# A change to a kernel

A Trainium2 kernel in raw Bass. Each change is traced through the code before it is run; then its result is given, and at the end why.

## The inputs

From the reference program:

~~~python
D_MODEL = 1024
BATCH = 1
SEQ = 256
DEPTH = 2
N_A = DEPTH // 2
N_B = DEPTH - N_A
CONV_WIDTH = 31
FFN_CONV_WIDTH = 3
D_FF = 2816
N_HEADS = 8
HEAD_DIM = D_MODEL // N_HEADS
WINDOWS = (128, 512, 2048)
DILATIONS = (1, 4, 16)
N_GROUPS = len(WINDOWS)
Q_WIDTH = N_GROUPS * N_HEADS * HEAD_DIM
BLOCK = 128
EPS = 1e-6
NEG_INF = -1e30
DEPTH_2 = 1
GRID_W = 64
CTX_LEN = 256
NH_M = 4
DQK_M = D_MODEL // 8
DV_M = D_MODEL // 4
MLSTM_CHUNK = 128
NH_D = 8
DH_D = D_MODEL // 16
Q_BLOCK = 128
ROPE_BASE = 10000.0
N_EXPERTS = 32
TOP_K = 4
D_FF_2 = D_MODEL
SWIGLU_LIMIT = 7.0
SWIGLU_ALPHA = 1.702
EXPERT_BLOCK = 128
NORM_EPS = 1e-6
SPLIT_SIZES = (NH_M * DQK_M, NH_M * DQK_M, NH_M * DV_M, 4 * NH_M, NH_M * DV_M,
               NH_D * 2 * DH_D, NH_D * 2 * DH_D, NH_D * 2 * DH_D, D_MODEL, D_MODEL)
IN_COLS = sum(SPLIT_SIZES)
_drawn_inputs = setup_inputs
def setup_inputs(seed=0):
    out = dict(first_inputs(seed))
    for name, value in second_inputs(seed + 1).items():
        if name != "x":
            out[name + "_2"] = value
    return out
def setup_inputs(seed=0):
    import zlib
    import numpy as np
    out = dict(_drawn_inputs(seed))
    spreads = {}
    factors = {'ffn_post_g': 3.363,
     'cm_b_in': 4.267,
     'cm_ln_b': 4.022,
     'kv_norm_g': 3.891,
     'ffn_dw_b': 4.194,
     'ctx_2': 2.962,
     'ada_b_2': 4.351,
     'norm1_g_2': 8.0,
     'norm2_g_2': 8.0,
     'mlstm_gate_b_2': 2.883,
     'mlstm_norm_g_2': 121.211,
     'diff_lambda_2': 8.0,
     'diff_norm_g_2': 40.819,
     'router_b_2': 36.247,
     'exp_b1_2': 38.282,
     'exp_b2_2': 200.0,
     'final_norm_g_2': 26.968}
    for name, (base, spread) in spreads.items():
        noise = np.random.default_rng([zlib.crc32(name.encode()), seed]).standard_normal(out[name].shape)
        drawn = base * np.exp(spread * noise) if base else spread * noise
        out[name] = jnp.asarray(drawn.astype(out[name].dtype))
    for name, factor in factors.items():
        out[name] = (out[name] * factor).astype(out[name].dtype)
    return out
~~~

## The kernel

This version passes the check below. Parts that the changes do not touch are left out, as marked.

~~~python
from contextlib import ExitStack
import numpy as np
import concourse.bass as bass
from concourse import mybir
P = 128
T = 256
D = 1024
KT = D // P
D_FF = 2816
FT = D_FF // P
TAPS = 31
GROUPS = 3
HEADS = 8
EXPERTS = 32
TOP_K = 4
CAP = 64
PAIRS = EXPERTS // 2
SLAB = 2048
RING = 5
EXPERT_RING = 8
STEPS = 12
# ... lines 22 to 27 left out
WORK = 4
# ... lines 29 to 49 left out
FIRST_UNIT, SLABS_OF, UNITS_OF = {}, {}, {}
# ... lines 51 to 85 left out
Q_ORDER = [4 * g + pair for pair in range(4) for g in range(GROUPS)]
# ... lines 87 to 92 left out
def constants():
# ... lines 94 to 113 left out
    parts = []
# ... lines 115 to 123 left out
class Steps:
    def __init__(self, eng, sem):
        self.eng, self.sem, self.n, self.base = eng, sem, 0, 0
# ... lines 127 to 130 left out
    def ended(self, upto=None):
        self.eng.wait_ge(self.sem, self.base + (self.n if upto is None else upto))
# ... lines 133 to 135 left out
def build(nc, d_x, d_ctx, d_par, d_con, d_mmask, d_rows, d_gatew, d_routerw, d_b1, d_b2, d_cond, d_dense, d_experts, d_out):
    ctx = ExitStack()
    with ctx:
# ... lines 139 to 151 left out
        def before(name):
            return shared.get(name, (name, 0))[1]
        def sem(name):
            name = shared.get(name, (name, 0))[0]
            if name not in sems:
                sems[name] = ctx.enter_context(nc.semaphore(name))
            return sems[name]
        def sb(name, n, parts=P):
# ... lines 160 to 162 left out
        X = sb("X", KT * T)[:, :].rearrange("p (c t) -> p c t", c=KT)
# ... lines 164 to 168 left out
        small = sb("small", 512)
        banks = [ctx.enter_context(nc.psum_tensor(f"bank{i}", [P, 512], F32)) for i in range(8)]
# ... lines 171 to 180 left out
        H = tiles(area(0, 2048), KT)
        SQ = tiles(area(2048, 2048), KT)
        RS = area(4096, 512)
        TMP = area(4608, 1024)
        NB = 5632
        PADW = TAPS - 1 + T
        G = tiles(area(NB, KT * PADW), KT)
# ... lines 188 to 210 left out
        UC = HM = tiles(area(NB + 9216, 2048), KT)
# ... lines 212 to 235 left out
        ACTT = tiles(area(1024, 1024), 8)
# ... lines 237 to 242 left out
        YE = area(NB + 9216, 1024)
# ... lines 244 to 260 left out
        EPS_COL = small[:, 120:121]
        EPS_D = small[:, 96:97]
        EPS_M = small[:, 97:98]
        RCOL = small[:, 98:100]
        NDIAG = YE[:, 0:T]
        ONE_COL = small[:, 122:123]
        GS1 = tiles(small[:, 128:144], 8)
        GS2 = small[:, 144:152]
        LAM = small[:, 152:160]
        LW = small[:, 160:288]
        DMX, DNM, DDEN, DREC = ([small[:, 288 + 8 * i + 4 * b:292 + 8 * i + 4 * b] for b in range(2)] for i in range(4))
        GW = small[:, 320:448].rearrange("p (k n) -> p k n", k=KT)
        def slab(g):
            return ring[:, (g % RING) * SLAB:(g % RING + 1) * SLAB]
        def slot_of(j):
            return j % EXPERT_RING if j < EXPERT_RING else (j - 1) % EXPERT_RING
        def expert_slot(j):
            return SLOTS[slot_of(j)]
        def slot_sem(j):
            return sem(f"slot{slot_of(j)}")
        def ring_step(j):
            return (j - 1) % EXPERT_RING + EXPERT_RING + 1
        def slab_loaded(eng, g):
            eng.wait_ge(sem(f"slab{g % RING}"), 16 * (g // RING + 1))
        def unit_ready(eng, u):
            eng.wait_ge(sem(f"unit{u % UNIT_BANKS}"), u // UNIT_BANKS + 1)
        def unit_half(eng, u, halves):
            eng.wait_ge(sem(f"read{u % UNIT_BANKS}"), 2 * (u // UNIT_BANKS) + halves)
# ... lines 289 to 293 left out
        def units_read(eng, name):
            last = FIRST_UNIT[name] + UNITS_OF[name]
            for u in range(last - UNIT_BANKS, last):
                unit_half(eng, u, 2)
# ... lines 298 to 301 left out
        def slab_used(eng, g):
            name, i = LOADS[g]
            if name == "ada":
                eng.wait_ge(sem("ada_done"), ada_products(i + 1))
            elif name == "gb":
                eng.wait_ge(sem("gb_done"), 2 * i + 2)
            elif name == "mk":
                unit_ready(eng, FIRST_UNIT[name] + 2 + i)
            elif UNITS_OF[name]:
                unit_ready(eng, FIRST_UNIT[name] + ((i + 1) * UNITS_OF[name] - 1) // SLABS_OF[name])
            else:
                eng.wait_ge(sem(name + "_slab"), before(name + "_slab") + i + 1)
        def extra_passes(eng):
            eng.wait_ge(sem("extra"), 1)
            return eng.value_load(NEXT[0:1, 0:1], min_val=0, max_val=3)
        def load_passes(eng, body):
            with eng.Fori(1, PAIRS // 2) as m:
                for odd in range(2):
                    body(m * 2, odd)
            extra = extra_passes(eng)
            with eng.If(extra > 0):
                with eng.Fori(PAIRS // 2, (extra + 1) * (PAIRS // 2)) as m:
                    for odd in range(2):
# ... lines 325 to 339 stand in the diff
        second = []
        for half in range(2):
            for i in range(2):
                second.append((FIRST_UNIT["mk"] + 2 * half + i, [MK[:, 2 * i + j, half * T:(half + 1) * T] for j in range(2)]))
        for name, to in (("mq", MQ), ("mv", MV), ("dq", DQ), ("dk", DK), ("dv", DV)):
            for i in range(SLABS_OF[name]):
                if name in ("mq", "dq"):
                    second.append((FIRST_UNIT[name] + i, [to[:, 2 * i + j, :] for j in range(2)]))
                    continue
                for half in range(2):
                    if name == "dk":
                        dst = [to[:, 2 * i + j, half * T:(half + 1) * T] for j in range(2)]
                    else:
                        dst = [to[:, 2 * half + j, i * T:(i + 1) * T] for j in range(2)]
                    second.append((FIRST_UNIT[name] + 2 * i + half, dst))
        def kvq(i, j):
            return K_T[:, 2 * i + j, :] if i < 12 else V_T[:, j, (i - 12) * T:(i - 11) * T]
        def q_tiles(i):
            at = Q_ORDER[i]
            return Q_T[:, 2 * at:2 * at + 2, :]
# ... lines 360 to 362 left out
            return banks[WORK + c // 2][:, (c % 2) * T:(c % 2 + 1) * T]
        block = ctx.enter_context(nc.Block())
        @block.sync
        def _(sp):
            sp.dma_start(X, d_x).then_inc(sem("x_in"), 16)
# ... lines 368 to 374 stand in the diff
            for g in range(DENSE_SLABS):
                if g == 1:
                    sp.dma_start(con[:, 0:first], d_con[:, 0:first]).then_inc(sem("con_in"), 16)
                    sp.dma_start(par[:, gains:NPAR], d_par[:, gains:NPAR]).then_inc(sem("par_in"), 16)
                if g == 2:
                    sp.dma_start(con[:, first:NCON], d_con[:, first:NCON]).then_inc(sem("tables_in"), 16)
                    sp.dma_start(rows[:, :], d_rows).then_inc(sem("rows_in"), 16)
                    sp.dma_start(GW, d_gatew).then_inc(sem("gatew_in"), 16)
                if g == RING - 1:
                    sp.dma_start(CSR, tiles(d_cond, 2)).then_inc(sem("cond_in"), 16)
                if g == SLAB_AT["ffn1_in", 1]:
                    sp.wait_ge(sem("att_out"), HEADS)
                    sp.dma_start(CT, d_ctx).then_inc(sem("ctx_in"), 16)
                if g == SLAB_AT["dk", 0]:
                    sp.wait_ge(sem("n9_sum"), before("n9_sum") + 1)
                    sp.dma_start(MMASK, tiles(d_mmask, 4)).then_inc(sem("mmask_in"), 16)
                if g == SLAB_AT["dv", 1]:
                    units_read(sp, "dq")
                    turn_halves("q_turned", TURNED[0], DQ)
                if g == SLAB_AT["go", 1]:
                    units_read(sp, "dk")
                    turn_halves("k_turned", TURNED[1], DK[:, :, T:2 * T])
                if g == SLAB_AT["wb", 1]:
                    sp.wait_ge(sem("d_pv"), HEADS)
                    first_load(0)
                    first_load(1)
                if g == SLAB_AT["wo", 0]:
                    sp.wait_ge(sem("b_out"), KT)
                    first_load(2)
                    sp.wait_ge(sem("do_root"), 4)
                    units_read(sp, "wa")
                    first_load(3)
                    sp.dma_start(RW, d_routerw).then_inc(sem("routerw_in"), 16)
                if g == SLAB_AT["wo", 2]:
                    sp.wait_ge(sem("ye"), 1)
                    sp.dma_start(YE[0:EXPERTS, :], d_b2).then_inc(sem("b2_in"), 16)
                if g >= RING:
                    slab_used(sp, g - RING)
                sp.dma_start(slab(g), d_dense[g]).then_inc(sem(f"slab{g % RING}"), 16)
            def expert_used(n, j):
                if j < 8:
                    sp.wait_ge(sem("up"), n * 8 + (j + 1))
                else:
                    sp.wait_ge(sem("down"), n * 4 + (4 + j - 8 + 1))
            unit_ready(sp, FIRST_UNIT["wb"] + 3)
            sp.wait_ge(sem("ye"), 1)
            sp.dma_start(B1, d_b1).then_inc(sem("b1_in"), 16)
            for e in range(2):
                sp.dma_start(LATE[e], d_experts[EXPERT_RING][:, e * SLAB:(e + 1) * SLAB]).then_inc(sem("late_in"), 16)
            units_read(sp, "wb")
            first_load(4)
            for j, held in ((5, (2, 3)), (6, (4,)), (7, (0, 1))):
                sp.wait_ge(sem("a_out"), KT)
                for g in range(DENSE_SLABS - RING, DENSE_SLABS):
                    if g % RING in held:
                        slab_used(sp, g)
                first_load(j)
            for j in range(EXPERT_RING + 1, 2 * STEPS):
                back = j - EXPERT_RING - (j <= 2 * EXPERT_RING)
                expert_used(back // STEPS, back % STEPS)
                first_load(j)
            def body(p, odd):
                for j in range(STEPS * odd, STEPS * odd + STEPS):
                    if j < EXPERT_RING:
                        back = j + 2 * STEPS - EXPERT_RING
                        expert_used(p - 2 + back // STEPS, back % STEPS)
                    else:
# ... lines 442 to 448 stand in the diff
                sp.dma_start(d_out[:, c:c + 2, :], H[:, c:c + 2, :]).then_inc(sem("out_done"), 16)
            sp.wait_ge(sem("out_done"), 64)
        @block.tensor
        def _(pe):
            def keep_busy(u, count):
                for _ in range(count):
                    nc.tensor.matmul(half_of(u, 1), ident, C("ident", T), start=True, stop=True)
            def product(u, g, src, token_major=False, wait_chunk=None, busy=0):
# ... lines 457 to 460 left out
                if wait_chunk:
                    keep_busy(u, busy)
                    for k in range(KT):
                        wait_chunk(k)
                        for j in range(2):
                            ins = nc.tensor.matmul(half_of(u, j), w[:, k, j * P:(j + 1) * P], src[:, k, :],
                                                   start=(k == 0 and j == 0), stop=(k == KT - 1), skip_group_check=True)
                    ins.then_inc(sem(f"unit{u % UNIT_BANKS}"), 1)
                    return
                for j in range(2):
                    for k in range(KT):
                        o = ubank(u)[:, j * T:(j + 1) * T]
                        if token_major:
                            ins = nc.tensor.matmul(o, src[:, k, j * P:(j + 1) * P], w[:, k, :],
                                                   start=(k == 0), stop=(k == KT - 1))
                        else:
                            ins = nc.tensor.matmul(o, w[:, k, j * P:(j + 1) * P], src[:, k, :],
                                                   start=(k == 0), stop=(k == KT - 1))
                ins.then_inc(sem(f"unit{u % UNIT_BANKS}"), 1)
            def stage(name, src, ready=None, token_major=False, first=0, count=None, busy=0):
                n = SLABS_OF[name] if count is None else count
                for i in range(first, first + n):
                    wait = (lambda k: pe.wait_ge(sem(ready), before(ready) + k + 1)) if ready and i == first else None
                    product(FIRST_UNIT[name] + i, SLAB_AT[name, i], src, token_major, wait, busy)
# ... lines 485 to 504 left out
            def stat(name, half, mat, sq=SQ, first=0, end=KT):
                for c in range(first, end):
                    pe.wait_ge(sem(name + "_sq"), before(name + "_sq") + c + 1)
                    ins = nc.tensor.matmul(banks[STAT][:, half * T:(half + 1) * T], mat, sq[:, c, :],
# ... lines 509 to 552 left out
            def attention():
                def scores(h):
# ... lines 555 to 559 left out
                    for qt, keys, ats in ((1, 256, (0, 256, 512)), (0, 128, (768, 896, 1024))):
                        for g in range(GROUPS):
                            at = ats[g]
# ... lines 563 to 573 left out
                for h in range(HEADS):
                    to = 0 if h + 1 < HEADS else WORK
# ... lines 576 to 601 left out
                    for g in range(GROUPS):
                        for kt in range(2):
                            v = V_T[:, kt, (g * HEADS + h) * P:(g * HEADS + h + 1) * P]
                            ins = nc.tensor.matmul(o[:, P:T], v, A_PT[:, (2 * g + kt) * P:(2 * g + kt + 1) * P],
                                                   start=(g == 0 and kt == 0), stop=(g == 2 and kt == 1),
                                                   skip_group_check=True)
# ... lines 608 to 632 left out
            def conv_taps(c, o, first, at):
                pe.wait_ge(sem("glu"), c + 1)
                for k in range(first, TAPS):
                    pe.wait_ge(sem("diag"), at + k - first + 1)
# ... lines 637 to 693 left out
            for t in range(4):
                src = (UC, H)[t // 2]
# ... lines 696 to 743 left out
            def m_values(h):
                pe.wait_ge(sem("m_pt"), 2 * h + 2)
                for v in range(2):
                    for kt in range(4):
                        at = h * T + v * P
# ... lines 749 to 838 left out
            def token_sums(name, c, first, last):
                pe.wait_ge(sem(name + "_sq"), before(name + "_sq") + c + 1)
                for t in range(2):
                    ins = nc.tensor.matmul(banks[0][:, t:t + 1], SQ[:, c, t * P:(t + 1) * P], C("mean1024", 1),
                                           start=(first and t == 0), stop=last, skip_group_check=True)
                if last:
# ... lines 845 to 853 left out
            def raw_logits(first, end):
                for k in range(first, end):
                    pe.wait_ge(sem("n10_h"), before("n10_h") + k + 1)
                    for t in range(2):
                        ins = nc.tensor.matmul(banks[STAT][:, 32 * t:32 * t + 32], H[:, k, t * P:(t + 1) * P], RW[:, k, :],
                                               start=(k == 0 and t == 0), stop=(k == KT - 1), skip_group_check=True)
                if end == KT:
# ... lines 861 to 891 left out
            nc.tensor.matmul(banks[1][:, 0:64], C("before"), SR[0], start=True, stop=False, skip_group_check=True)
            nc.tensor.matmul(banks[1][:, 32:64], ones, M0, start=False, stop=True, skip_group_check=True)\
# ... lines 894 to 897 left out
            def gather(n, first=0, end=KT):
                pe.wait_ge(sem("sel"), n + 1)
                for c in range(first, end):
                    for t in range(2):
                        ins = nc.tensor.matmul(banks[4 + c // 4][:, (c % 4) * P:(c % 4 + 1) * P], U2T[:, t, c * P:(c + 1) * P],
                                               SEL[:, t, :], start=(t == 0), stop=(t == 1))
# ... lines 904 to 910 stand in the diff
                    for c in (2 * j, 2 * j + 1):
                        ins = nc.tensor.matmul(banks[6 + j % 2][:, (c % 2) * T:(c % 2 + 1) * T], YE[:, c * P:(c + 1) * P],
                                               SGT, start=True, stop=True)
                    ins.then_inc(sem("scattered"), 1)
            def fixed(p, j):
                return isinstance(p, int) and j <= EXPERT_RING
            def expert_loaded(p, j):
                if fixed(p, j):
                    if j < EXPERT_RING:
                        pe.wait_ge(slot_sem(j), 16)
                    else:
                        pe.wait_ge(sem("late_in"), 32)
                else:
                    pe.wait_ge(slot_sem(ring_step(j)), p * (16 * STEPS // EXPERT_RING) + 16 * ((j - 1) // EXPERT_RING + 1))
            def expert_slab(p, j, e):
                if fixed(p, j) and j == EXPERT_RING:
                    return LATE[e]
                return expert_slot(j if fixed(p, j) else ring_step(j))[:, e * SLAB:(e + 1) * SLAB]
            def up(p, odd, first, end):
                n = p + odd
                for i in range(first, end):
                    if i % 2 == 0:
                        pe.wait_ge(sem("up_read"), n * 8 + (i + 2))
                        nc.tensor.matmul(banks[i // 2 % 2][:, :], ONEH[:, i // 2, :], B1,
                                         start=True, stop=False, skip_group_check=True)
                    expert_loaded(p, STEPS * odd + i)
                    for k in range(KT):
                        if i == 0 and k == 4:
                            pe.wait_ge(sem("xgt"), n * 2 + 2)
                        for e in range(2):
                            o = banks[i // 2 % 2][e * CAP:(e + 1) * CAP, i % 2 * T:(i % 2 + 1) * T]
                            w = expert_slab(p, STEPS * odd + i, e).rearrange("p (k n) -> p k n", k=KT)
                            ins = nc.tensor.matmul(o, XGT[:, k, e * CAP:(e + 1) * CAP], w[:, k, :],
                                                   start=False, stop=(k == KT - 1), skip_group_check=True)
                    ins.then_inc(sem("up"), 1)
            def hidden(n):
                for c in range(4):
                    pe.wait_ge(sem("act"), n * 4 + (c + 3))
                    for j in range(2):
                        ins = nc.tensor.transpose(banks[6 + c // 2][:, (c % 2 * 2 + j) * P:(c % 2 * 2 + j + 1) * P],
# ... lines 951 to 971 stand in the diff
                pe.wait_ge(sem("hot"), n * 2 + 2)
                pe.wait_ge(sem("xgt"), n * 2 + 1)
                up(p, odd, 0, 4)
                scatter(n, 0, 2)
                pe.wait_ge(sem("selg"), n + 1)
                for t in range(2):
                    ins = nc.tensor.transpose(banks[4][:, t * P:(t + 1) * P], SELG[:, t, :], ident)
                ins.then_inc(sem("selg_t"), 1)
                scatter(n, 2, 4)
                up(p, odd, 4, 8)
                if not last:
                    pe.wait_ge(sem("sgt"), n + 2)
                    gather(n + 1, 0, 6)
                pe.wait_ge(sem("scat_read"), n * 4 + 6)
# ... lines 986 to 992 stand in the diff
            pe.wait_ge(sem("u2_out"), 4)
            gather(0)
            pe.wait_ge(sem("gate_w"), 1)
            for t in range(2):
                ins = nc.tensor.transpose(banks[2][0:EXPERTS, t * P:(t + 1) * P], SR[1][:, 32 * t:32 * t + 32], ident)
            ins.then_inc(sem("gate_t"), 1)
            pe.wait_ge(sem("b1_in"), 16)
# ... lines 1000 to 1007 stand in the diff
            for c in range(4, KT):
                token_sums("n11", c, False, c == KT - 1)
            for _ in range(2):
                nc.tensor.matmul(banks[2][:, 0:T], ident, C("ident", T), start=True, stop=True)
            pe.wait_ge(sem("n11_diag"), 1)
            nc.tensor.matmul(banks[1][:, 0:T], ones, NDIAG, start=True, stop=True).then_inc(sem("n11_wide"), 1)
        @block.scalar
        def _(act):
            def square(name, src, ready=None, sq=SQ, first=0, end=KT):
                for c in range(first, end):
                    if ready:
                        act.wait_ge(sem(ready), before(ready) + c + 1)
                    nc.scalar.activation(sq[:, c, :], src(c), ACT.Square).then_inc(sem(name + "_sq"), 1)
            def root_table(name):
                if before(name + "_root"):
                    act.wait_ge(sem(name + "_root"), before(name + "_root"))
                nc.scalar.activation(small[:, 121:122], EPS_COL, ACT.Sqrt)
            def root(name, half):
                act.wait_ge(sem(name + "_sum"), before(name + "_sum") + 1)
                nc.scalar.activation(RS[:, half * T:(half + 1) * T], banks[STAT][:, half * T:(half + 1) * T],
                                     ACT.Sqrt, bias=EPS_COL).then_inc(sem(name + "_root"), 1)
            def scaled(name, ready, gain):
                for c in range(KT):
                    act.wait_ge(sem(ready), before(ready) + c + 1)
                    nc.scalar.activation(H[:, c, :], X[:, c, :], ACT.Copy, scale=par_col(*gain(c))).then_inc(sem(name + "_h"), 1)
                    nc.scalar.activation(SQ[:, c, :], X[:, c, :], ACT.Square).then_inc(sem(name + "_sq"), 1)
            def squared_acc(layer, name):
                for c in range(0, KT, 2):
# ... lines 1036 to 1040 left out
                    for i in (c, c + 1):
                        nc.scalar.activation(SQ[:, i, :], acc(i), ACT.Square).then_inc(sem(name + "_sq"), 1)
            def ffn_in(layer, beside=None):
                name = f"ffn{layer}_in"
                for j in range(FT + 1):
                    if beside:
                        beside(j)
                    if j < FT:
# ... lines 1049 to 1052 left out
                        for half, buf in ((0, F_CA), (1, F_CG)):
                            c = half * FT + j
                            nc.scalar.activation(buf[:, j % 2, :], F_U[j % 2][:, half, :], ACT.Identity,
# ... lines 1056 to 1062 left out
            def attention():
# ... lines 1064 to 1072 left out
                for h in range(HEADS):
                    for n in range(3):
# ... lines 1075 to 1077 left out
                        w, at = 512 if n < 2 else 128, n if h + 1 < HEADS else WORK + n
# ... lines 1079 to 1083 left out
                    nc.scalar.copy(MERGED[:, h, :], banks[7][:, 0:T]).then_inc(sem("att_out"), 1)
# ... lines 1085 to 1088 left out
            for c in range(KT):
                nc.scalar.activation(XG[:, c, :], X[:, c, :], ACT.Copy, scale=par_col("mix_pre", c)).then_inc(sem("n0_g"), 1)
# ... lines 1091 to 1144 left out
            for c in range(KT):
                nc.scalar.activation(SQ[:, c, :], X[:, c, :], ACT.Copy, scale=par_col("mix_pre", 8 + c)).then_inc(sem("n5_h"), 1)
# ... lines 1147 to 1154 left out
            for i in range(4):
                u = FIRST_UNIT["o"] + i
                unit_ready(act, u)
                for j in (2 * i, 2 * i + 1):
                    nc.scalar.activation(SQ[:, j, :], half_of(u, j % 2), ACT.Square).then_inc(sem("n6_sq"), 1)
                for j in (2 * i, 2 * i + 1):
                    nc.scalar.copy(Y[:, j, :], half_of(u, j % 2)).then_inc(read_sem(u), 1)
# ... lines 1162 to 1183 left out
            def take(first, last):
                for i in range(first, last):
                    if i % 2 == 0:
                        u, dst = second[i]
                        unit_ready(act, u)
                        for j in range(2):
                            nc.scalar.copy(dst[j], half_of(u, j)).then_inc(read_sem(u), 1)
# ... lines 1191 to 1215 left out
            for h in range(4):
# ... lines 1217 to 1222 left out
                for b in range(2):
                    act.wait_ge(sem("m_tr"), 2 * h + b + 1)
                    nc.scalar.copy(MPT[:, 2 * b:2 * b + 2, :], tiles(banks[6 + b][:, :], 2)).then_inc(sem("m_pt"), 1)
# ... lines 1226 to 1231 left out
                nc.scalar.copy(HM[:, 2 * h:2 * h + 2, :], tiles(banks[4][:, :], 2)).then_inc(sem("m_out"), 1)
                act.wait_ge(sem("m_out"), h + 1)
                for c in (2 * h, 2 * h + 1):
                    nc.scalar.activation(SQM[:, c, :], HM[:, c, :], ACT.Square).then_inc(sem("hm_sq"), 1)
# ... lines 1236 to 1242 left out
            def d_out(h):
                act.wait_ge(sem("d_pv"), h + 1)
                nc.scalar.copy(DO[:, h, :], banks[2][:, 0:T]).then_inc(sem("d_out"), 1)
                act.wait_ge(sem("d_out"), h + 1)
                nc.scalar.activation(SQD[:, h, :], DO[:, h, :], ACT.Square).then_inc(sem("do_sq"), 1)
            d_exps(0)
            act.wait_ge(sem("hm_sum"), 2)
            nc.scalar.copy(RSM[:, 512:1024], banks[1][:, :]).then_inc(sem("hm_kept"), 1)
            raw_gb(1)
            for h in range(HEADS):
# ... lines 1253 to 1261 left out
                for b in range(2):
                    act.wait_ge(sem("d_tr"), 2 * h + b + 1)
                    nc.scalar.copy(DPT[:, 2 * b:2 * b + 2, :], tiles(banks[b][:, :], 2)).then_inc(sem("d_pt"), 1)
            d_out(HEADS - 1)
            for b in range(4):
                act.wait_ge(sem("do_sum"), (1, 2, 2, 3)[b])
                nc.scalar.activation(RSD[:, 512 * b:512 * b + 512], banks[4 + b][:, :], ACT.Sqrt, bias=EPS_D,
# ... lines 1269 to 1271 left out
            nc.scalar.activation(small[:, 121:122], EPS_COL, ACT.Sqrt)
            for i in range(4):
                for c in (2 * i, 2 * i + 1):
                    unit_half(act, FIRST_UNIT["wo"] + i, c % 2 + 1)
                    nc.scalar.activation(SQ[:, c, :], X[:, c, :], ACT.Square).then_inc(sem("n10_sq"), 1)
                for c in (2 * i, 2 * i + 1):
                    nc.scalar.activation(H[:, c, :], X[:, c, :], ACT.Copy, scale=GS2[:, c:c + 1]).then_inc(sem("n10_h"), 1)
            act.wait_ge(sem("n10_sum"), before("n10_sum") + 1)
            nc.scalar.activation(RCOL, banks[0][:, 0:2], ACT.Sqrt, bias=EPS_COL).then_inc(sem("n10_root"), 1)
# ... lines 1281 to 1291 left out
                    act.wait_ge(sem("gathered"), n * 2 + (b + 1))
                    for c in range(4 * b, 4 * b + 4):
                        ins = nc.scalar.activation(XGT[:, c, :], banks[4 + b][:, (c % 4) * P:(c % 4 + 1) * P], ACT.Identity,
                                                   bias=MOD[:, 24 + c, 0:1])
                    ins.then_inc(sem("xgt"), 1)
            def sigmoid(n, c):
# ... lines 1298 to 1303 stand in the diff
                sigmoid(n, 1)
                act.wait_ge(sem("selg_t"), n + 2)
                act.wait_ge(sem("scattered"), n * 4 + 4)
                nc.scalar.copy(SGT, banks[4][:, 0:256]).then_inc(sem("sgt"), 1)
                sigmoid(n, 2)
                sigmoid(n, 3)
                if not last:
                    spread(n + 1, (0,))
                act.wait_ge(sem("down"), n * 4 + 4)
                for b in range(2):
                    act.wait_ge(sem("act_t"), n * 2 + (b + 3))
# ... lines 1315 to 1331 stand in the diff
        def _(dve):
            me = Steps(dve, sem("dve_steps"))
            V = nc.vector
            def rstd(name, half):
                dve.wait_ge(sem(name + "_root"), before(name + "_root") + 1)
                r = RS[:, half * T:(half + 1) * T]
                me(V.reciprocal(r, r))
                return r
            def normed(name, r, gain, dst=H):
                for c in range(KT):
                    V.scalar_tensor_tensor(dst[:, c, :], X[:, c, :], par_col(*gain(c)), r, ALU.mult,
                                           ALU.mult).then_inc(sem(name + "_h"), 1)
            def residual(name, r, y, gain):
                t = tiles(TMP, 4)
                for c in range(KT + 1):
# ... lines 1347 to 1350 left out
                    if c:
                        me.ended(me.n - (c < KT))
                        V.tensor_tensor(X[:, c - 1, :], X[:, c - 1, :], t[:, (c - 1) % 4, :], ALU.add)\
                         .then_inc(sem(name + "_x"), 1)
            def presum(name, first=1, end=KT, to="_presum"):
                for c in range(first, end):
                    dve.wait_ge(sem(name + "_sq"), before(name + "_sq") + c + 1)
                    if c > 1:
                        dve.wait_ge(sem(name + to), before(name + to) + c - 1)
                    V.tensor_tensor(SQ[:, 0, :], SQ[:, 0, :], SQ[:, c, :], ALU.add).then_inc(sem(name + to), 1)
            def ffn_in(layer, beside=None):
                name = f"ffn{layer}_in"
                for j in range(FT + 1):
                    if beside:
                        beside(j)
                    if j < FT:
# ... lines 1367 to 1370 left out
                        for back in (1, 2):
                            for half, buf in ((0, F_CA), (1, F_CG)):
                                if back == 1:
                                    dve.wait_ge(sem(f"ffn{layer}_tap"), before(f"ffn{layer}_tap") + 2 * j + 2)
                                else:
                                    me.ended(me.n - 1 + half)
                                c = half * FT + j
                                o = buf[:, j % 2, back:T]
                                ins = V.scalar_tensor_tensor(
                                    o, F_U[j % 2][:, half, 0:T - back],
# ... lines 1381 to 1442 left out
            V.memset(EPS_COL, EPS).then_inc(sem("eps_set"), 1)
# ... lines 1444 to 1459 left out
            def conv(c, own=(TAPS, TAPS), between={}):
                dve.wait_ge(sem("glu"), c + 2)
                for k in range(TAPS):
                    for j in between.get(k, ()):
                        glu(j)
                    for i in range(2):
                        if k >= own[i]:
                            continue
                        w, src = par_col("cm_dw", k * 8 + c + i), G[:, c + i, k:k + T]
# ... lines 1469 to 1538 left out
            def first_shift():
# ... lines 1540 to 1547 left out
                V.tensor_reduce(LAM[:, 0:2], tiles(LW, 2), AX.X, ALU.add).then_inc(sem("lam_dot"), 1)
# ... lines 1549 to 1715 left out
            V.memset(YE, 0.0).then_inc(sem("ye"), 1)
# ... lines 1717 to 1779 left out
            def select(to, at, cols, weight=None, signal=None):
                for t in range(2):
                    for e in range(2):
                        ins = V.tensor_scalar(to[:, t, e * CAP:(e + 1) * CAP], C("slot", CAP), at[:, t, cols + e:cols + e + 1],
# ... lines 1784 to 1790 left out
            me(V.tensor_reduce(SR[5][:, 6:8], halves(SR[7]), AX.X, ALU.add))
# ... lines 1792 to 1797 left out
            me.do(V.tensor_reduce(full, banks[0][:, 64:96], AX.X, ALU.max))
# ... lines 1799 to 1801 left out
            dve.sem_inc(sem("scat_read"), 2)
            dve.sem_inc(sem("moe_steps"), 1)
            me(V.tensor_scalar(SR[5][:, 17:18], full, float(CAP), None, ALU.is_gt))
            me(V.scalar_tensor_tensor(SR[5][:, 18:19], full, 2.0 * CAP, SR[5][:, 17:18], ALU.is_gt, ALU.add))
            V.scalar_tensor_tensor(NEXT, full, 3.0 * CAP, SR[5][:, 18:19], ALU.is_gt, ALU.add).then_inc(sem("extra"), 1)
# ... lines 1807 to 1809 left out
            for r in range(4):
                if r:
                    me.do(V.tensor_scalar(POSA[:, :, 32 * r:32 * r + 32], halves(SR[8]), -1.0 - CAP * r, None, ALU.add))
# ... lines 1813 to 1815 left out
            def one_hot(p):
                for e in range(2):
                    V.tensor_copy(ONEH[:, :, e * CAP:(e + 1) * CAP], by_row[:, :, bass.ds(p * 2 + e, 1)]
                                  .to_broadcast([P, 4, CAP])).then_inc(sem("hot"), 1)
            dve.wait_ge(sem("sel"), 1)
            MOE_STEPS = 6
            def squares_paired(c):
                dve.wait_ge(sem("n11_sq"), before("n11_sq") + c + 2)
                V.tensor_tensor(SQ[:, c, :], SQ[:, c, :], SQ[:, c + 1, :], ALU.add).then_inc(sem("n11_pairs"), 1)
            def add_scattered(n, last=False):
                dve.wait_ge(sem("scat_read"), n * 4 + 2)
                for j in range(4):
                    dve.wait_ge(sem("scattered"), n * 4 + (j + 1))
                    for c in (2 * j, 2 * j + 1):
# ... lines 1830 to 1837 stand in the diff
                dve.wait_ge(sem("sel"), n + 1)
                moe.ended(0)
                moe.do(V.tensor_copy(POSC, POSA[:, :, bass.ds(n * 2, 4)]))
                moe.do(V.tensor_copy(GATC, GATA[:, :, bass.ds(n * 2, 2)]))
                moe.ended()
                dve.wait_ge(sem("selg_t"), n + 1)
                select(SELG, POSC, 0, GATC, "selg")
                if not last:
                    dve.wait_ge(sem("gathered"), n * 2 + 2)
                    select(SEL, POSC, 2, signal="sel")
                for c in range(4):
                    glu, lin, sig = GL[:, c % 2, :], LN[:, c % 2, :], SGM[:, c % 2, :]
                    bank = banks[c % 2][:, :].rearrange("p (i g n) -> p i g n", i=2, g=2)
                    dve.wait_ge(sem("act"), n * 4 + (c + 1))
                    dve.wait_ge(sem("up"), n * 8 + (2 * c + 2))
                    V.tensor_scalar(tiles(glu, 2), bank[:, :, 0, :], 7.0, None, ALU.min).then_inc(sem("up_read"), 1)
                    V.tensor_scalar(tiles(lin, 2), bank[:, :, 1, :], 7.0, -7.0, ALU.min, ALU.max)\
                     .then_inc(sem("up_read"), 1)
                    dve.wait_ge(sem("up_read"), n * 8 + (2 * c + 6))
                    moe(V.scalar_tensor_tensor(lin, lin, 1.0, glu, ALU.add, ALU.mult))
                    dve.wait_ge(sem("sig"), n * 4 + (c + 1))
                    if c == 0:
                        dve.wait_ge(sem("act_t"), n * 2 + 2)
                    V.tensor_tensor(ACTS[:, c, :], lin, sig, ALU.mult).then_inc(sem("act"), 1)
                    if c == 1:
                        add_scattered(n)
                if not last:
                    dve.wait_ge(sem("up"), n * 8 + 8)
                    one_hot((n + 1) % PAIRS)
                assert moe.n == MOE_STEPS
            passes(dve, body)
            n_end = total_pairs(dve)
            add_scattered(n_end, last=True)
            dve.wait_ge(sem("scat_read"), n_end * 4 + 6)
            dve.wait_ge(sem("n11_root"), before("n11_root") + 1)
# ... lines 1873 to 1877 left out
def slabs(w, halves=1):
    n = w.shape[1] // 256
    return w.reshape(KT, P, halves, n, 256 // halves).transpose(3, 1, 0, 2, 4).reshape(n, P, SLAB)
def columns(a):
    return np.ascontiguousarray(a).reshape(-1, P).T
def kernel(**inputs):
# ... lines 1884 to 1889 left out
    weights = {
        "ada": a["ada_w_2"][0].T.reshape(ADA_SLABS, 2, P, D).transpose(0, 2, 1, 3).reshape(ADA_SLABS, P, SLAB),
# ... lines 1892 to 1897 left out
    for i in range(2):
        weights[f"ffn{i}_in"] = slabs(a["ffn_w_in"][i], 2)
        weights[f"ffn{i}_out"] = a["ffn_w_out"][i].reshape(FT // 2, 2, P, D).transpose(0, 2, 1, 3)\
            .reshape(FT // 2, P, SLAB)
    dense = np.stack([weights[name][i] for name, i in LOADS])
# ... lines 1903 to 1910 stand in the diff
        a["ada_b_2"], a["norm1_g_2"], a["norm2_g_2"], a["mlstm_norm_g_2"], a["diff_norm_g_2"],
        a["final_norm_g_2"])], axis=1)
    rows = np.concatenate([a["diff_lambda_2"].reshape(-1), a["mlstm_gate_b_2"].reshape(-1),
                           a["router_b_2"].reshape(-1)])
    feature_major = lambda x: x.T.reshape(KT, P, -1).transpose(1, 0, 2)
    arrays = {
        "x": feature_major(a["x"][0]), "ctx": feature_major(a["ctx_2"][0]), "par": par, "con": constants(), "mmask": mlstm_masks(),
        "rows": np.broadcast_to(rows, (P, NROW)), "gatew": mg.reshape(KT, P, 16).transpose(1, 0, 2),
        "routerw": a["router_w_2"][0].reshape(KT, P, EXPERTS).transpose(1, 0, 2), "b1": a["exp_b1_2"][0].reshape(EXPERTS, 2, KT, P).transpose(0, 2, 1, 3).reshape(EXPERTS, 4, 512).transpose(1, 0, 2).reshape(P, 512),
        "b2": a["exp_b2_2"][0],
        "cond": np.broadcast_to(np.concatenate([a["c_2"].reshape(-1), a["c_ctx_2"].reshape(-1)]), (P, 2 * D)),
        "dense": dense, "experts": experts.reshape(PAIRS * STEPS, P, 2 * SLAB),
# ... lines 1923 to 1930 left out
    return out.transpose(2, 1, 0).reshape(1, T, D)
~~~

## The check

Each version is built for the chip and then run in the instruction-level simulator with its race detector on. The run must end, and the outputs must be finite and agree with the reference within bounds. A version can fail by a data race, a semaphore race, a deadlock, NaN or inf, wrong values, a read of memory that it has not written, or a refusal by the build. The simulator fills memory that was never written with NaN and refuses most reads of bytes that still belong to an earlier tile. The race detector takes semaphore waits and drains, with what follows from them, as order. Queue order serves between TensorE's matmuls and transposes, except in the row-tile case below; on another engine it does not order a compute instruction's write after an earlier compute instruction's read, whatever the distance. It also counts as data races, when nothing orders them, two engines on one PSUM bank and 32-partition quadrant, reads included; two matmuls from different row tiles of one tiling mode into one bank and quadrant; and two Pool instructions in which different Q7 cores both read or both write the same 16 partitions, the cores being counted from each operand's start partition. A wait on an engine's compute instruction covers its earlier compute instructions. Most reads of SBUF or PSUM bytes last written under another tensor's name are refused, padding included.

## Change 1, to the kernel above

~~~diff
--- before.py
+++ after.py
@@ -325,15 +325,17 @@
                         body(m * 2, odd)
         def passes(eng, body):
             body(0, 0)
-            with eng.Fori(0, PAIRS // 2 - 1) as m:
+            with eng.Fori(0, PAIRS // 2 - 2) as m:
                 body(m * 2, 1)
                 body(m * 2 + 2, 0)
             extra = extra_passes(eng)
             loaded[eng] = extra
             with eng.If(extra > 0):
-                with eng.Fori(PAIRS // 2 - 1, (extra + 1) * (PAIRS // 2) - 1) as m:
+                with eng.Fori(PAIRS // 2 - 2, (extra + 1) * (PAIRS // 2) - 2) as m:
                     body(m * 2, 1)
                     body(m * 2 + 2, 0)
+            body(extra * PAIRS + (PAIRS - 4), 1)
+            body(extra * PAIRS + (PAIRS - 2), 0)
             body(extra * PAIRS + (PAIRS - 2), 1, True)
         def total_pairs(eng):
             return (loaded[eng] + 1) * PAIRS
@@ -368,7 +370,11 @@
             first, gains = CON["upto"], PAR["cm_b_in"]
             sp.dma_start(par[:, 0:gains], d_par[:, 0:gains]).then_inc(sem("gains_in"), 16)
             def first_load(j):
-                sp.dma_start(expert_slot(j), d_experts[j]).then_inc(slot_sem(j), 16)
+                if j < 2 * STEPS - 1:
+                    sp.dma_start(expert_slot(j), d_experts[j]).then_inc(slot_sem(j), 16)
+                else:
+                    sp.dma_start(expert_slot(j)[:, 0:SLAB], d_experts[j][:, 0:SLAB]).then_inc(slot_sem(j), 16)
+                    sp.dma_start(expert_slot(j)[:, SLAB:], d_experts[j][:, SLAB:]).then_inc(sem("last_half"), 16)
             def turn_halves(name, to, src):
                 for p in range(0, P, 16):
                     sp.dma_start(to[p:p + 16, :, :], src[p ^ 16:(p ^ 16) + 16, :, :]).then_inc(sem(name), 16)
@@ -442,7 +448,12 @@
                         back = j - EXPERT_RING
                         expert_used(p + back // STEPS, back % STEPS)
                     src = d_experts[bass.ds(p % PAIRS * STEPS + j, 1)].rearrange("o p n -> (o p) n")
-                    sp.dma_start(expert_slot(ring_step(j)), src).then_inc(slot_sem(ring_step(j)), 16)
+                    to = expert_slot(ring_step(j))
+                    if j < 2 * STEPS - 1:
+                        sp.dma_start(to, src).then_inc(slot_sem(ring_step(j)), 16)
+                    else:
+                        sp.dma_start(to[:, 0:SLAB], src[:, 0:SLAB]).then_inc(slot_sem(ring_step(j)), 16)
+                        sp.dma_start(to[:, SLAB:], src[:, SLAB:]).then_inc(sem("last_half"), 16)
             load_passes(sp, body)
             for c in range(0, KT, 2):
                 sp.wait_ge(sem("n11_h"), before("n11_h") + c + 2)
@@ -904,7 +915,7 @@
                     if c % 4 == 3:
                         ins.then_inc(sem("gathered"), 1)
             def scatter(n, first=0, end=4, ye_halves=2):
-                pe.wait_ge(sem("ye"), n * 2 + (ye_halves - 1))
+                pe.wait_ge(sem("ye"), n * 2 + ye_halves - 1)
                 pe.wait_ge(sem("sgt"), n + 1)
                 for j in range(first, end):
                     pe.wait_ge(sem("scat_read"), n * 4 + (j + 1))
@@ -951,21 +962,32 @@
                                                   ACTS[:, c, j * P:(j + 1) * P], ident)
                     if c % 2:
                         ins.then_inc(sem("act_t"), 1)
-            def down(p, odd):
+            def down(p, odd, first=0, end=4, last=False):
                 n = p + odd
-                pe.wait_ge(sem("ye"), n * 2 + 1)
-                for i in range(4):
+                if first == 0:
+                    pe.wait_ge(sem("ye"), n * 2 + 1)
+                for i in range(first, end):
+                    half, at = i // 2, 4 * (i % 2)
                     expert_loaded(p, STEPS * odd + 8 + i)
-                    if i % 2 == 0:
-                        pe.wait_ge(sem("act_out"), n * 2 + (i // 2 + 1))
-                    for kk in range(2):
-                        k = 2 * i + kk
-                        for half in range(2):
+                    if half == 0:
+                        pe.wait_ge(sem("act_out"), n * 2 + (i + 1))
+                    parts = 1 + (odd and i == 3)
+                    for part in range(parts):
+                        if part:
+                            pe.wait_ge(sem("last_half"), p * 8 + 16)
+                        n_out = 512 // parts
+                        for k in range(4):
                             for e in range(2):
-                                w = expert_slab(p, STEPS * odd + 8 + i, e).rearrange("p (k n) -> p k n", k=2)
-                                ins = nc.tensor.matmul(banks[2 + half][e * CAP:(e + 1) * CAP, :],
-                                                       ACTT[:, k, e * CAP:(e + 1) * CAP],
-                                                       w[:, kk, half * 512:(half + 1) * 512], start=(k == 0), stop=(k == 7))
+                                if parts == 1:
+                                    w = expert_slab(p, STEPS * odd + 8 + i, e)
+                                else:
+                                    w = expert_slab(p, STEPS * odd + 8 + i, part)[:, e * 1024:(e + 1) * 1024]
+                                ins = nc.tensor.matmul(banks[2 + half][e * CAP:(e + 1) * CAP, part * n_out:(part + 1) * n_out],
+                                                       ACTT[:, at + k, e * CAP:(e + 1) * CAP],
+                                                       w.rearrange("p (k n) -> p k n", k=4)[:, k, :],
+                                                       start=(at + k == 0), stop=(at + k == 7), skip_group_check=True)
+                        if last and i == 3 and part == 0:
+                            ins.then_inc(sem("last_part"), 1)
                     ins.then_inc(sem("down"), 1)
             def body(p, odd, last=False):
                 n = p + odd
@@ -986,7 +1008,12 @@
                 hidden(n)
                 if not last:
                     gather(n + 1, 6, 8)
-                down(p, odd)
+                    down(p, odd)
+                else:
+                    down(p, odd, 0, 2)
+                    for j in range(2):
+                        scatter(n + 1, j, j + 1, ye_halves=1)
+                    down(p, odd, 2, 4, True)
             pe.sem_inc(sem("down"), 4)
             pe.sem_inc(sem("act_t"), 2)
             pe.sem_inc(sem("selg_t"), 1)
@@ -1000,8 +1027,8 @@
             pe.wait_ge(sem("b2_in"), 16)
             passes(pe, body)
             n_end = total_pairs(pe)
-            for j in range(4):
-                scatter(n_end, j, j + 1, ye_halves=1 + j // 2)
+            for j in range(2, 4):
+                scatter(n_end, j, j + 1, ye_halves=j)
             for i in range(2):
                 pe.wait_ge(sem("n11_pairs"), i + 1)
                 token_sums("n11", 2 * i, i == 0, False)
@@ -1298,6 +1325,9 @@
                 act.wait_ge(sem("up_read"), n * 8 + (2 * c + 5))
                 act.wait_ge(sem("act"), n * 4 + (c + 1))
                 nc.scalar.activation(SGM[:, c % 2, :], GL[:, c % 2, :], ACT.Sigmoid, scale=1.702).then_inc(sem("sig"), 1)
+            def final_square(n, c):
+                act.wait_ge(sem("scat_read"), n * 4 + (3 + c // 2))
+                nc.scalar.activation(SQ[:, c, :], X[:, c, :], ACT.Square).then_inc(sem("n11_sq"), 1)
             def body(p, odd, last=False):
                 n = p + odd
                 sigmoid(n, 0)
@@ -1315,17 +1345,26 @@
                     nc.scalar.copy(ACTT[:, 4 * b:4 * b + 4, :], tiles(banks[6 + b][:, :], 4)).then_inc(sem("act_out"), 1)
                 if not last:
                     spread(n + 1, (1,))
-                act.wait_ge(sem("down"), n * 4 + 8)
-                for b in range(2):
-                    nc.scalar.copy(YE[:, 512 * b:512 * b + 512], banks[2 + b][:, :]).then_inc(sem("ye"), 1)
+                if last:
+                    act.wait_ge(sem("n11_root"), before("n11_root"))
+                    nc.scalar.activation(small[:, 121:122], EPS_COL, ACT.Sqrt)
+                act.wait_ge(sem("down"), n * 4 + 6)
+                nc.scalar.copy(YE[:, 0:512], banks[2][:, :]).then_inc(sem("ye"), 1)
+                if not last:
+                    act.wait_ge(sem("down"), n * 4 + 8)
+                    nc.scalar.copy(YE[:, 512:1024], banks[3][:, :]).then_inc(sem("ye"), 1)
+                else:
+                    for c in range(4):
+                        final_square(n + 1, c)
+                    act.wait_ge(sem("last_part"), 1)
+                    nc.scalar.copy(YE[:, 512:768], banks[3][:, 0:256]).then_inc(sem("ye"), 1)
+                    act.wait_ge(sem("down"), n * 4 + 8)
+                    nc.scalar.copy(YE[:, 768:1024], banks[3][:, 256:512]).then_inc(sem("ye"), 1)
             spread(0)
             passes(act, body)
             n_end = total_pairs(act)
-            act.wait_ge(sem("n11_root"), before("n11_root"))
-            nc.scalar.activation(small[:, 121:122], EPS_COL, ACT.Sqrt)
-            for c in range(KT):
-                act.wait_ge(sem("scat_read"), n_end * 4 + (3 + c // 2))
-                nc.scalar.activation(SQ[:, c, :], X[:, c, :], ACT.Square).then_inc(sem("n11_sq"), 1)
+            for c in range(4, KT):
+                final_square(n_end, c)
             act.wait_ge(sem("n11_sum"), before("n11_sum") + 1)
             nc.scalar.activation(RCOL, banks[0][:, 0:2], ACT.Sqrt, bias=EPS_COL).then_inc(sem("n11_root"), 1)
         @block.vector
@@ -1830,8 +1869,9 @@
                         ins = V.scalar_tensor_tensor(X[:, c, :], banks[6 + j % 2][:, c % 2 * T:(c % 2 + 1) * T],
                                                      MOD[:, 40 + c, 0:1], X[:, c, :], ALU.mult, ALU.add)
                     ins.then_inc(sem("scat_read"), 1)
-                    if last and j in (1, 2):
-                        squares_paired(2 * j - 2)
+                    if last and j == 1:
+                        squares_paired(0)
+                        squares_paired(2)
             def body(p, odd, last=False):
                 n = p + odd
                 moe.n, moe.base = 0, n * MOE_STEPS + 1
@@ -1903,8 +1943,10 @@
     experts = np.empty((PAIRS, STEPS, P, 2, SLAB), np.float32)
     experts[:, :8] = a["exp_w1_2"][0].reshape(PAIRS, 2, KT, P, 2, 8, P).transpose(0, 5, 3, 1, 2, 4, 6)\
         .reshape(PAIRS, 8, P, 2, SLAB)
-    experts[:, 8:] = a["exp_w2_2"][0].reshape(PAIRS, 2, 4, 2, P, D).transpose(0, 2, 4, 1, 3, 5)\
-        .reshape(PAIRS, 4, P, 2, SLAB)
+    w2 = a["exp_w2_2"][0].reshape(PAIRS, 2, 2, 4, P, 2, 512).transpose(0, 5, 2, 4, 1, 3, 6)
+    experts[:, 8:] = w2.reshape(PAIRS, 4, P, 2, SLAB)
+    experts[1::2, 11] = w2[1::2, 1, 1].reshape(PAIRS // 2, P, 2, 4, 2, 256).transpose(0, 1, 4, 2, 3, 5)\
+        .reshape(PAIRS // 2, P, 2, SLAB)
     par = np.concatenate([columns(v) for v in (
         a["mix_pre_g"], a["mix_post_g"], a["ffn_pre_g"], a["ffn_post_g"], a["cm_b_in"], a["cm_dw"], a["cm_dw_b"],
         a["cm_ln_g"], a["cm_ln_b"], a["cm_b_out"], a["kv_norm_g"], a["ffn_dw"], a["ffn_dw_b"],
~~~

### Trace

1. Hunks in order:
 - `passes`: the loop loses one trip, and two bodies are unrolled before the last.
 - `first_load` and the sync `body`: step 23 is loaded by two DMAs, the first on its slot semaphore and the second on new `last_half`.
 - `scatter`: the `ye` wait is rewritten.
 - `down`: output halves become outermost (banks 2, 3), step 11 of odd pairs is cut into two 256-column parts, and `last_part` is new.
 - Tensor last body: two scatters move inside `down`. The tail keeps j=2,3.
 - ScalarE: `final_square`, earlier Sqrt, YE copies from banks 2 and 3 split, with three in the last body.
 - VectorE: both `squares_paired` calls come after j=1.
 - Host: `exp_w2_2` is repacked.

2. `passes`. With extra=0, `Fori(0, 6)` covers `body(0,1)`, `body(2,0)` up to m=5: `body(10,1)`, `body(12,0)`. Then come (12,1), (14,0), (14,1,True), which is n=0..15 once each. With extra=1 the second loop is m=6..13, ending at `body(28,0)`, followed by (28,1), (30,0), (30,1). The sequence is complete. In the unrolled calls p comes from a register value, as in the old last call, so `fixed` is false and `p * 24` counts the slot semaphores. This closes.

3. Loads of step 23. `ring_step(23)` = 22%8+9 = 15, and `slot_of(15)` = 6. In the first pass, slot 6 gets loads 6, 15 and 23, so 48. The tensor wait is 0 + 16*(22//8+1) = 48. Only the first DMA increments that semaphore, so the count holds. `last_half` waits for `p * 8 + 16`: 16 at p=0, 32 at p=2, 128 at p=14, with one 16 per pass. Could two `last_half` DMAs be in flight together? The next user of slot 6 is j=7 of the following pass, gated by `expert_used(p - 1, 11)`, a wait for `down` at (p-1)*4+8. That increment follows part 1, which waited for `last_half`. The next step 23 is later still. No mixing.

4. Layout. `w2` has axes (pair, half, k-half, P, e, k, 512), so step index = 2*half + k-half, matching `half, at = i // 2, 4 * (i % 2)`. Each e slab is 4*512 = 2048 columns. For odd pairs, step 11 becomes (P, part, e, k, 256). The slab is chosen by `part`, then `[e*1024:(e+1)*1024]`, with k=4 and n=256. This matches `part * n_out`. The values agree.

5. Accumulation flags. Bank 2: start at i=0,k=0, stop at i=1,k=3. Bank 3: start at i=2,k=0. Both parts of i=3 have at=4, so neither has a start and the bits set at i=2 survive. By the Trainium skill's PSUM page, a matmul without `first_mm` adds where the bit is set, so 256-column pieces add correctly. e=0 and e=1 use separate quadrants.

6. Does `down` read ACTT early? i=0 waits for `act_out` n*2+1 and uses tiles 0-3. i=1 waits for n*2+2 and uses tiles 4-7. Both are ready before half 1. Closed.

7. `ye` counts. The memset gives 1 and each pair gives 2. In the last body (n=15), the first copy gives 32, the next 33, the third 34. `scatter(16, j, j+1, ye_halves=1)` waits for 32+1-1 = 32 and reads YE columns 0..511, which the first copy wrote. The tail with n_end=16 waits for 33 at j=2 (512..767) and 34 at j=3 (768..1023). All correct.

8. Early scatters and banks 6 and 7. `hidden(15)` wrote them and ScalarE read them into ACTT. PE has waited for `act_out` n*2+2 at i=1 before the scatter. `scat_read` at 16*4+1 and +2 needs only reads finished in `add_scattered(15)`. `sgt` reaches 17 from the copy of body 15. The scatter therefore neither races nor hangs here.

9. Progress of the last body. ScalarE waits for `down` at 15*4+6 = 66, reached after i=1 because of the initial 4, then copies bank 2 and raises `ye` to 32. PE scatters j=0,1. VectorE, after its passes, adds them and raises `scat_read` to 67 and 68. ScalarE squares chunks 0..3 (waits 67, 68). VectorE's two `squares_paired` calls need `n11_sq` +2 and +4, given by those four squares. PE meanwhile runs i=2,3 without needing ScalarE. No cycle.

10. SQ written earlier, at area columns 2048..3071. What is still being read? ACTT at 1024..2047 does not overlap. The slabs of i=2,3 sit in slots 5 and 6. Their positions are in left-out lines, so they are not used for the verdict. SGT was already read by scatters 1..3 while chunks 0,1 were squared in the old order. The printed lines show no overlap.

11. Bank 2 copy beside half 1. ScalarE reads `banks[2]` after `down` n*4+6 while PE writes `banks[3]`: different banks, so this is allowed. The next pair's bank 2 write waits for `ye` at (n+1)*2+1, which counts both copies. Closed.

12. Bank 3 in the last body. After part 0 of i=3, PE executes `if last and i == 3 and part == 0: ins.then_inc(sem("last_part"), 1)`. It then goes to part 1: `pe.wait_ge(sem("last_half"), p * 8 + 16)`, then matmuls into `banks[3][e*CAP:(e+1)*CAP, 256:512]`. ScalarE executes `act.wait_ge(sem("last_part"), 1)` and then `nc.scalar.copy(YE[:, 512:768], banks[3][:, 0:256])`. Do disjoint columns save it? The PSUM page of the Trainium skill says that two engines on the same bank and quadrant collide even at disjoint columns, so they do not.

13. Is there an order between them? PE's part 1 waits only for `last_half`, which a DMA increments, and for nothing ScalarE does after the copy. The copy waits for part 0 only. The later `down` n*4+8 wait stands after the copy in ScalarE's queue, before the copy of columns 256:512. Neither access therefore precedes the other. The copy reads all 128 partitions and part 1 writes all four quadrants, so the same bank and quadrants are touched on every run, whatever `extra` is.

14. Remaining places. The Sqrt into `small[:, 121:122]` keeps its wait for `n11_root`. The tail squares 4..7 wait for 69 and 70, from scatters 2 and 3. These are sound.

15. Ranking: the only fault found is the unordered pair on bank 3 between PE's part 1 matmuls and ScalarE's copy of part 0. Counts, layout and progress hold up. The forecast is a PSUM bank conflict reported by the race detector in the last pair.

Verdict before the run: it fails with a data race (chance of passing: 4 in 100).

### Result

The version failed with a data race.

~~~text
PsumBankConflict: PSUM bank conflict (core 0): Activation READ(bank3) and the earlier PE WRITE(bank3) both use PSUM bank 3, partitions 0-31, and nothing orders them: the earlier instruction is PE instruction #6718 and engine Activation is only synchronized with PE instructions through #6711.
Prior Instruction I-7649 :  PE Matmult out=[dt.float32@bank3_set+256:[[512, 64], [1, 256]]] in=[dt.float32@ring_set+11008:[[16384, 128], [1, 256]], dt.float32@arena_set+1920:[[29400, 128], [1, 64]]] start_tensor_calc=False stop_tensor_calc=True tile_size=(128, 64) tile_position=(0, 0) 
Current Instruction I-9409 : ACT TensorCopy wait:S[last_part]>=1 out=[dt.float32@arena_set+15360:[[29400, 128], [1, 256]]] in=[dt.float32@bank3_set:[[512, 128], [1, 256]]]  update:S[ye]++1
Prior Instruction Traceback:
  File
~~~

## Trying a fix

Steps 12 and 13 found it: PE #6718 writes `bank3_set+256`, part 1, while ScalarE's `last_part` wait covers PE only through #6711. The repair needs part 1 ordered after the part 0 copy, which raises `ye` to `n * 2 + 3`; that copy can still overlap the `last_half` load.

~~~diff
--- before.py
+++ after.py
@@ -976,4 +976,6 @@
                         if part:
                             pe.wait_ge(sem("last_half"), p * 8 + 16)
+                            if last:
+                                pe.wait_ge(sem("ye"), n * 2 + 3)
                         n_out = 512 // parts
                         for k in range(4):
~~~

At n=15 `ye` stands at 31; the bank 2 copy makes it 32 and the part 0 copy 33, the count awaited. ScalarE reaches that copy through four squares, which need only scatters PE has already issued, so no cycle arises. The last copy's increment to 34 follows the wait through `down`. Other passes never take the new wait. The remaining risk is a fault in the tail that the stop at bank 3 hid, but its printed counts close. Chance of passing: 90 in 100.

The patched version passed the check.

The run confirms the added `ye` wait in the simulator; the patched version was not run on a chip. It cures the fault. It gives up the overlap of part 1 with the part 0 copy, and holds part 1 behind the four squares too. The squares need more than the issued scatters: they wait for `scat_read`, which VectorE raises after it has added the scattered products. VectorE's first two additions do not wait for part 1, so there is still no cycle. The 31 to 34 assume `extra` is 0. Moving the copy behind `down` at `n * 4 + 8` would also order it.

## Why change 1 failed

The deciding rule is in the message and in the Trainium skill's PSUM page: two engines may not use one bank and 32-partition quadrant at once. Before the change ScalarE copied both banks after `down` at `n * 4 + 8`, when that pair had no product left to write into either bank.

On a chip, overlap would raise `PSUM_COLLISION` and can corrupt the read; how often the two overlap is not run.

The trace in hindsight. The forecast before the first run was right, and steps 12 and 13 decided it.

Recounted with `extra` at 0: `ye` 32, 33, 34; `down` 66; slot semaphore 48; `last_half` 16, 32, 128; squares waiting at 67 to 70. The same `ye` count of 33 that the tail scatter at j=2 awaits now also releases part 1.

Step 10 rests in part on left-out slot positions and left them open. The patched version keeps the early squares and the order of the scatters and passes, which settles that doubt for the simulator only. No second fault showed.

To carry over. When a change signals part of a PSUM bank as finished so that another engine can evacuate it early, check whether TensorE still writes other columns of that bank and quadrant. If it does, either a wait must order those writes and the evacuation, or the later columns need another bank or other quadrants, with their accumulation started there.
